# A change to a kernel

A Trainium2 kernel in raw Bass. Each change is traced through the code before it is run; then its result is given, and at the end why.

## The inputs

From the reference program:

~~~python
D_MODEL = 1024
BATCH = 1
SEQ = 512
DEPTH = 1
D_MIX = D_MODEL
D_GROUP = D_MIX // 4
HEAD_DIM = 64
N_HEADS = D_GROUP // HEAD_DIM
Q_BLOCK = 128
RWKV_LORA = 32
CONV_WIDTH = 4
LRU_C = 8.0
RMS_EPS = 1e-6
GN_EPS = 64e-5
N_RWKV_SHIFT = 3 * D_GROUP + 2 * RWKV_LORA
N_IN = 14 * D_GROUP + N_HEADS + 2 * RWKV_LORA
DEPTH_2 = 2
GRID_W = 64
CTX_LEN = 256
N_MIXERS = 4
GROUP_W = D_MODEL // N_MIXERS
MIX_W = N_MIXERS * GROUP_W
N_FOURIER = GROUP_W // HEAD_DIM
N_DIFF = GROUP_W // HEAD_DIM
DIFF_QK = HEAD_DIM // 2
DIFF_V = HEAD_DIM
N_NA = GROUP_W // HEAD_DIM
NA_KH_MAX = 8
NA_KW = 16
N_GMLP = GROUP_W // HEAD_DIM
CHUNK = 128
D_FF = 2816
CONV_W = 3
ROPE_BASE = 10000.0
EPS = 1e-6
IN_W = GROUP_W + 3 * GROUP_W + 3 * GROUP_W + 2 * GROUP_W
_drawn_inputs = setup_inputs
def setup_inputs(seed=0):
    out = dict(first_inputs(seed))
    for name, value in second_inputs(seed + 1).items():
        if name != "x":
            out[name + "_2"] = value
    return out
def setup_inputs(seed=0):
    import zlib
    import numpy as np
    out = dict(_drawn_inputs(seed))
    spreads = {}
    factors = {'rwkv_w2': 8.0,
     'rwkv_a0': 4.527,
     'rwkv_a2': 4.866,
     'rwkv_k_k': 4.205,
     'rwkv_k_a': 3.335,
     'rwkv_ln_g': 4.309,
     'rwkv_ln_b': 8.0,
     'lru_b_a': 8.0,
     'lru_b_x': 8.0,
     'g_mix_2': 8.0,
     'g_ffn_2': 6.663,
     'diff_qn_2': 8.0,
     'diff_kn_2': 8.0,
     'diff_lam_2': 8.0,
     'diff_subln_2': 64.0,
     'na_qn_2': 8.0,
     'na_kn_2': 8.0,
     'na_rpb_2': 64.0,
     'gmlp_norm_2': 8.0,
     'gmlp_b_2': 8.0,
     'ffn_conv_b_2': 7.089}
    for name, (base, spread) in spreads.items():
        noise = np.random.default_rng([zlib.crc32(name.encode()), seed]).standard_normal(out[name].shape)
        drawn = base * np.exp(spread * noise) if base else spread * noise
        out[name] = jnp.asarray(drawn.astype(out[name].dtype))
    for name, factor in factors.items():
        out[name] = (out[name] * factor).astype(out[name].dtype)
    return out
~~~

## The kernel

This version passes the check below. Parts that the changes do not touch are left out, as marked.

~~~python
from contextlib import ExitStack
import numpy as np
import concourse.bass as bass
from concourse import mybir
F32 = mybir.dt.float32
F32R = mybir.dt.float32r
ALU = mybir.AluOpType
ACT = mybir.ActivationFunctionType
AX = mybir.AxisListType.X
ds = bass.ds
P = 128
D = 1024
KD = D // P
S = 512
C = 256
NT = S // P
CT = C // P
MT = NT + CT
G = 256
H = 4
HD = 64
# ... lines 22 to 27 left out
PAD = 4
# ... lines 29 to 33 left out
FQ, FK, SQ, SK, RR, RK, RV, MISC, LX, GATE = 0, 2, 4, 6, 8, 10, 12, 14, 15, 17
# ... lines 35 to 69 left out
DK, DQ, NK, NQ, FO = 0, 2, 4, 6, 8
# ... lines 71 to 75 left out
MOD_ROWS = 32
# ... lines 77 to 111 left out
        self.sem = ctx.enter_context(nc.semaphore(name))
        self.n = 0
        self.base = 0
    def up(self, instruction, by=1):
        instruction.then_inc(self.sem, by)
        self.n += by
        return self.n
def start_phase(K):
    for s in K.signals.values():
        s.base = s.n
def link(eng, signal, instruction):
    eng.wait_ge(signal.sem, signal.up(instruction))
def exp_and_log(act):
    act.preload_act_table_set("natural_log_exp_and_others")
# ... lines 126 to 128 left out
    def _(e):
        e.drain().then_inc(K.met.sem, 1)
        e.wait_ge(K.met.sem, goal)
    @K.block.vector
    def _(e):
        e.drain().then_inc(K.met.sem, 1)
        e.wait_ge(K.met.sem, goal)
    @K.block.scalar
    def _(e):
        e.drain().then_inc(K.met.sem, 1)
        e.wait_ge(K.met.sem, goal)
    @K.block.gpsimd
    def _(e):
        e.drain().then_inc(K.met.sem, 1)
        e.wait_ge(K.met.sem, goal)
    K.met.n = goal
    start_phase(K)
def arena(K, ctx, name, shape, dtype=F32):
    K.serial += 1
    return ctx.enter_context(K.nc.sbuf_tensor(f"{name}_{K.serial}", shape, dtype))
def arena_pair(K, ctx, name, shape):
    return arena(K, ctx, name + "_high", shape, F32R), arena(K, ctx, name + "_low", shape, F32R)
# ... lines 151 to 155 left out
def const(K, name, rows=slice(0, P)):
    if name in CONST:
        a, b = CONST[name]
        return K.cst[rows, a:b]
    a, b = CONST_FIRST[name]
    return K.cst_first[rows, a:b]
def rounded(K, name, n=0):
    at = (("ident", "causal_add", "head_row").index(name) + n) * P
    return K.cst_round[:, at:at + P]
def prm(K, name, col=0, n=1, rows=slice(0, P)):
    a = PRM[name][0] + col
    return K.prm[rows, a:a + n]
def row(K, name, first=0, n=G):
# ... lines 169 to 172 left out
    def _(sp):
        for j in range(RING):
            if j == 1:
                for n in range(4):
                    sp.wait_ge(K.x_slice[n].sem, 16)
                sp.wait_ge(K.signals["loaded"].sem, 32)
            sp.dma_start(K.ring[:, j], K.w_units[j]).then_inc(K.slot_full[j].sem, 16)
        with sp.Fori(0, n_units // RING - 1) as i:
            for j in range(RING):
                sp.wait_ge(K.unit_used.sem, i * RING + j + 1)
                sp.dma_start(K.ring[:, j], K.w_units[ds(i * RING + (j + RING), 1)]
                             .rearrange("u p n -> (u p) n")).then_inc(K.slot_full[j].sem, 16)
        for u in range(n_units - n_units % RING, n_units):
            sp.wait_ge(K.unit_used.sem, u - RING + 1)
            sp.dma_start(K.ring[:, u % RING], K.w_units[u]).then_inc(K.slot_full[u % RING].sem, 16)
def first_norm(K, src, dst, t, rstd, gain):
    square, added, stat, rstd_ready, scaled, high_ready, low_ready = (K.signals[n] for n in (
        "square", "added", "stat", "rstd", "normed", "high_ready", "low_ready"))
    @K.block.scalar
    def _(act):
        exp_and_log(act)
        for k in range(KD):
            if k % 2 == 0:
                act.wait_ge(K.x_slice[k // 2].sem, 16)
            square.up(act.activation(t[:, k, :], src[:, k, 0:S], ACT.Square))
        act.wait_ge(stat.sem, stat.base + 1)
        link(act, K.act_step, act.activation(rstd, K.ps[0][:, :], ACT.Ln, bias=K.eps[:, 0:1], scale=1.0 / D))
        rstd_ready.up(act.activation(rstd, rstd, ACT.Exp, scale=-0.5))
        for k in range(KD):
            act.wait_ge(scaled.sem, scaled.base + k + 1)
            high_ready.up(act.copy(dst[0][:, k, :], t[:, k, :]))
            if k == 3:
                split_high(K, act, 0, 1)
    @K.block.tensor
    def _(pe):
        pe.wait_ge(K.signals["loaded"].sem, K.signals["loaded"].n)
        pe.wait_ge(added.sem, added.base + 1)
        stat.up(pe.matmul(K.ps[0][:, :], const(K, "ones"), rstd, start=True, stop=True))
# ... lines 211 to 229 left out
def finish_norm(K, src, dst, parts, t, rstd, extra=None):
    stat, rstd_ready, scaled, high_ready, low_ready = (K.signals[n] for n in (
        "stat", "rstd", "normed", "high_ready", "low_ready"))
# ... lines 233 to 235 left out
    def _(pe):
        for n, (c0, w, _, _, total, ready, _) in enumerate(parts):
            pe.wait_ge(K.signals["added"].sem, ready)
            stat.up(pe.matmul(banks[n][:, 0:w], const(K, "ones"), total, start=True, stop=True))
        if extra is not None:
            pe.wait_ge(K.signals["added"].sem, extra[1])
            stat.up(pe.matmul(K.ps[7][:, :], const(K, "ones"), extra[0], start=True, stop=True))
        for _ in range(4 - len(parts)):
            pe.matmul(K.ps[5][:, :], const(K, "ones"), table, start=True, stop=True)
    @K.block.scalar
    def _(act):
        for n, (c0, w, _, shift, _, _, eps) in enumerate(parts):
# ... lines 248 to 256 left out
        if extra is not None:
            act.wait_ge(stat.sem, stat.base + len(parts) + 1)
# ... lines 259 to 261 left out
    def _(dve):
        for n, (c0, w, gain, shift, _, _, _) in enumerate(parts):
            dve.wait_ge(rstd_ready.sem, rstd_ready.base + n + 1)
            for k in range(KD):
                scaled.up(dve.scalar_tensor_tensor(t[:, k, c0:c0 + w], src[:, k, c0:c0 + w], gain(k),
                                                   rstd[:, c0:c0 + w], ALU.mult, ALU.mult))
                if n == 0 and k == 5:
                    split_low(K, dve, 0, 1)
            for k in range(KD):
                dve.wait_ge(high_ready.sem, high_ready.base + n * KD + k + 1)
                high = dst[0][:, k, c0:c0 + w].bitcast(F32)
                low_ready.up(dve.scalar_tensor_tensor(dst[1][:, k, c0:c0 + w], t[:, k, c0:c0 + w],
                                                      shift(k), high, ALU.add, ALU.subtract))
def split_moving(K, src, dst, w, units=range(KD)):
    high_ready, low_ready = K.signals["high_ready"], K.signals["low_ready"]
    @K.block.scalar
    def _(act):
        for k in range(KD):
            high_ready.up(act.copy(dst[0][:, k, 0:w], src[:, units[k], 0:w]))
    @K.block.vector
    def _(dve):
        for k in range(KD):
            dve.wait_ge(high_ready.sem, high_ready.base + k + 1)
            low_ready.up(dve.tensor_tensor(dst[1][:, k, 0:w], src[:, units[k], 0:w], dst[0][:, k, 0:w].bitcast(F32),
                                           ALU.subtract))
def split_high(K, act, i, j, guard=True):
# ... lines 288 to 291 left out
    act.copy(K.w_high[:, q % 2], K.ring[:, q % RING]).then_inc(K.high_split.sem, 1)
def split_low(K, dve, i, j):
    q = K.unit + j
    dve.wait_ge(K.high_split.sem, i * RING + (K.high_split.n + j))
    dve.tensor_tensor(K.w_low[:, q % 2], K.ring[:, q % RING], K.w_high[:, q % 2].bitcast(F32),
                      ALU.subtract).then_inc(K.unit_used.sem, 1)
def split_first(K):
    @K.block.scalar
    def _(act):
        split_high(K, act, 0, 0, guard=False)
    K.high_split.n += 1
    @K.block.vector
    def _(dve):
        split_low(K, dve, 0, 0)
# ... lines 306 to 314 left out
def in_turns(eng, count, body, last_apart=False):
# ... lines 316 to 324 left out
    elif turns > 2:
        with eng.Fori(1, turns) as i:
            for j in range(RING):
# ... lines 328 to 336 stand in the diff
                            n == 0, n == KD - 1)
    return mm
def opening_part(K, pe, q, j, moving, s, part, pace=None):
    bank, a, b = ((j, 0, S), (4 + j, S, S + C))[s]
    ready = K.signals[("high_ready", "low_ready")[part]]
    for k in range(KD):
        if pace is not None:
            pe.wait_ge(ready.sem, pace[part] + k + 1)
        high, low = weights(K, q, k)
        mm = pe.matmul(K.ps[bank][:, 0:b - a], high, moving[part][:, k, a:b], start=(k == 0 and part == 0),
                       stop=(k == KD - 1 and part == 1), skip_group_check=True)
# ... lines 348 to 351 left out
def open_latents(K, pe, q, moving, pace):
# ... lines 353 to 355 left out
    opening_part(K, pe, q + 1, 1, moving, 0, 0)
    return opening_part(K, pe, q, 0, moving, 0, 1, pace)
def open_context(K, pe, q, moving, pace):
# ... lines 359 to 365 stand in the diff
    early_lat = gather is not None and with_ctx
    @K.block.tensor
    def _(pe):
        def unit(i, j):
            q, opening = first + j, isinstance(i, int) and i == 0
            if paired and opening and j == 0:
                open_latents(K, pe, q, moving, waits[0])
                opening_part(K, pe, q + 1, 1, moving, 0, 1)
                open_context(K, pe, q, moving, waits[1]).then_inc(K.unit_done.sem, 1)
                return
            if paired and opening and j == 1:
                unit_part(K, pe, q, 1, moving, 1).then_inc(K.unit_done.sem, 1)
                return
            pe.wait_ge(K.unit_used.sem, i * RING + (q + 1))
            if not opening:
                pe.wait_ge(main_free.sem, i * RING + (j + main_free.base + 1 - RING))
# ... lines 382 to 392 stand in the diff
    def _(dve):
        def add(n, entries=range(len(gather or ()))):
            for i in entries:
                total, squares = gather[i][:2]
                dve.wait_ge(square.sem, square.base + n * len(gather) + i + 1)
# ... lines 398 to 404 left out
        def unit(i, j):
            opening = isinstance(i, int) and i == 0
# ... lines 407 to 452 left out
def softmax_attention(K, items, neg_lam=None, beside=None, dve_beside=None, act_beside=None,
                      end=True, slots=2, follows=None):
    n_comp = len(items[0]["scores"])
    scored, max_ready, exped, weighted, turned_up, turned_out, mixed, put = (K.signals[n] for n in (
        "scored", "max_ready", "exped", "weighted", "turned_up", "turned_out", "mixed", "put"))
# ... lines 458 to 460 left out
    with ExitStack() as ctx:
# ... lines 462 to 568 left out
        def _(act):
            def exponentials(t):
                kw = items[t]["kw"]
                if t >= depth:
                    act.wait_ge(turned_up.sem, turned_up.base + t - depth + 1)
                for c in range(n_comp):
                    act.wait_ge(max_ready.sem, max_ready.base + t * n_comp + c + 1)
                    exped.up(act.activation(probs[:, t % depth, c, 0:kw], score_tile(t, c, 0, kw), ACT.Exp,
                                            bias=neg_max[:, t, c:c + 1], accum_out=row_sum[:, t, c:c + 1]))
            def copy_turned(t):
                act.wait_ge(turned_up.sem, turned_up.base + t + 1)
# ... lines 580 to 593 left out
def to_feature_major(K, y, tiles, put):
    turned_up, put_done = K.signals["turned_up"], K.signals["put"]
    @K.block.tensor
    def _(pe):
        for u in range(2):
            for n, m in enumerate(tiles):
                mm = pe.transpose(K.ps[u][:, n * P:n * P + P], y[:, m, u * P:u * P + P], const(K, "ident"))
            turned_up.up(mm)
    @K.block.vector
    def _(dve):
        for u in range(2):
# ... lines 605 to 611 stand in the diff
        i, r = h // 2, slice(64 * (h % 2), 64 * (h % 2) + HD)
        for t in range(NT):
            kw = (t + 1) * P
            q = p[r, FQ + i, PAD + t * P:PAD + t * P + P]
            items.append(dict(
                scores=[[[(q, p[r, FK + i, PAD:PAD + kw], 0, kw),
# ... lines 618 to 624 stand in the diff
        turn(pe, t)
    def dve_beside(dve, t):
        if t == first_pass:
            dve.wait_ge(K.mods_summed.sem, 1)
# ... lines 629 to 636 stand in the diff
    prod = small(0, 128).rearrange("p (l a d) -> p l a d", l=2, a=2)
    dot = small(128, 4).rearrange("p (l a) -> p l a", l=2)
# ... lines 639 to 701 left out
    def normal_act(act, t):
# ... lines 703 to 709 left out
        elif t == 11:
            act.wait_ge(lam_ready.sem, lam_ready.base + 1)
            link(act, K.act_step, act.activation(K.final[:, 0, :], K.final[:, 0, :], ACT.Ln))
# ... lines 713 to 725 stand in the diff
    sp = [[triangle((RR, RR + 1, RK, RK + 1, MISC), b, t) for t in range(NT)] for b in range(2)]
    w = [[triangle((FQ, FQ + 1, FK, FK + 1, RV), b, t) for t in range(NT)] for b in range(2)]
    z_rooms = (RV + 1, LX, LX + 1)
    def z_part(n):
# ... lines 730 to 737 stand in the diff
        return sp_parts[:, h % 2, part, places[t]:places[t + 1]]
    steps = [(h, t) for h in range(H) for t in reversed(range(NT))]
    part_at = {2 * n + 1: k for n, k in enumerate(TILE_ORDER[:6])}
    @K.block.tensor
    def _(pe):
# ... lines 743 to 772 left out
            mixed.up(mm)
        for n in range(len(steps) + 2):
# ... lines 775 to 781 stand in the diff
            if n % NT == 3 and n > NT:
                mix(n // NT - 1)
# ... lines 784 to 788 left out
    def _(act):
# ... lines 790 to 812 left out
        def weigh(n):
            h, t = steps[n]
            act.wait_ge(diff.sem, diff.base + n + 1)
            part = w[h % 2][t]
# ... lines 817 to 823 stand in the diff
            elif n == len(steps):
                split_soft(n - 1)
# ... lines 826 to 832 left out
        split_high(K, act, 0, 0, guard=False)
        act.wait_ge(put.sem, put.base + H)
# ... lines 835 to 837 left out
    def _(dve):
# ... lines 839 to 853 left out
        def differ(n):
            h, t = steps[n]
            dve.wait_ge(summed.sem, summed.base + n + 1)
            if h >= 2 and t == NT - 1:
                dve.wait_ge(mixed.sem, mixed.base + h - 1)
            diff.up(dve.tensor_tensor(w[h % 2][t], z_part(n),
                                      K.ps[2 + n % 2][:, t * P:S], ALU.subtract))
# ... lines 861 to 864 left out
        def low(n):
            k = TILE_ORDER[n]
            dve.wait_ge(high_ready.sem, high_ready.base + n + 1)
            low_ready.up(dve.tensor_tensor(parts[1][:, k, :], p[:, GATE + k, PAD:], parts[0][:, k, :].bitcast(F32),
                                           ALU.subtract))
        for to, name in ((tri_ge, "tri_ge"), (ones, "ones"), (ident, "ident"), (big, "stick_big")):
            dve.tensor_copy(to, const(K, name))
# ... lines 872 to 882 stand in the diff
                output(n // NT - 2)
# ... lines 884 to 893 left out
def recur_and_project(K, pairs, p, v, h, scratch, small):
# ... lines 895 to 898 left out
    mixed, low_ready, projected, act_out, kk_out, normed = (sig[n] for n in (
        "prepared", "soft", "scored", "exped", "weighted", "summed"))
    fox_gate, fox_soft, bonus_up = sig["fox_gate"], sig["fox_soft"], sig["bonus_up"]
    rwkv_ready, turned_up, turned_out = sig["rwkv_ready"], sig["turned_up"], (sig["turned_out"], sig["put"])
# ... lines 903 to 915 left out
    gate, gate_abs, gate_min = p[gate_rows, MISC, PAD:], scratch[gate_rows, 11], low[gate_rows, :]
# ... lines 917 to 929 left out
    rooms = [[scratch[:, n] for n in range(7)],
             [scratch[:, n] for n in range(7, 12)] + [p[:, LX + n, PAD:] for n in range(2)]]
# ... lines 932 to 950 left out
    def first_high(act, n):
# ... lines 952 to 954 left out
        act.copy(K.w_high[:, n % 2], K.ring[:, q % RING]).then_inc(K.high_split.sem, 1)
# ... lines 956 to 964 left out
    def _(pool):
        sig["padded"].up(pool.memset(p[:, :, 0:PAD], 0.0))
        K.loaded_late.up(pool.dma_start(lora, K.lora_dram), 16)
        pool.wait_ge(norm_low.sem, normed_x)
        K.loaded_late.up(pool.dma_start(lru_w, K.lru_w_dram.rearrange("p (a b) -> p a b", a=4)), 16)
# ... lines 970 to 972 left out
        K.pairs_modulated, K.mods_summed, K.mods_copied = 0, sig["mods_summed"], sig["mods_copied"]
# ... lines 974 to 1169 left out
    def _(pool):
        for g in range(NT // 2):
            for lev in range(1, STEPS):
                for b in range(2):
                    n = g * STEPS + lev - 1
                    pool.wait_ge(taken.sem, taken.base + 2 * g + b + 1)
                    if n:
                        pool.wait_ge(m_up[b].sem, m_up[b].base + n)
                    mask = const(K, "level")[:, lev * HD:lev * HD + HD]
                    x_ready[b].up(pool.tensor_tensor(x_mat[b].rearrange("p e i t -> p (e i) t"),
                                                     a_mat[b][:, 0].rearrange("p e i t -> p (e i) t"), four(mask),
                                                     ALU.mult))
# ... lines 1182 to 1510 left out
    K.unit = K.unit_used.n = FIRST_ENTRIES
    K.high_split.n = N1T + len(ORDER)
# ... lines 1513 to 1516 left out
    for _ in range(min(n, MOD_PAIRS - K.pairs_modulated)):
# ... lines 1518 to 1522 left out
        which = int(g >= MOD_PASS[0])
        row_group = g - which * MOD_PASS[0]
        at = MOD_ROWS - 2 - 2 * row_group
# ... lines 1526 to 1545 left out
        mm = pe.matmul(K.ps[6][:, j * MOD_ROWS:(j + 1) * MOD_ROWS], K.mods_by_row[:, which, j * P:j * P + P],
                       const(K, "fold"), start=True, stop=True)
    return mm
def take_modulations(K, dve, which):
    first, groups = ((0, MOD_PASS[0]), (MOD_PASS[0], MOD_PASS[1]))[which]
    bias = prm(K, "b_ada", 0, 2 * 6 * KD)
# ... lines 1552 to 1554 left out
        ins = dve.tensor_tensor(
            mods[:, units, :],
            K.ps[6][:, j * MOD_ROWS:j * MOD_ROWS + 2 * groups].rearrange("p (g s) -> p g s", s=2),
            bias[:, units].unsqueeze(2).to_broadcast([P, groups, 2]), ALU.add)
# ... lines 1559 to 1563 left out
    for layer in range(2):
        for n, (name, at) in enumerate((("g_mix", KD), ("g_ffn", 4 * KD))):
# ... lines 1566 to 1570 left out
def modulated_norm(K, layer, which, with_ctx, h, t, rstd, sums, gain=None, eps=None, extra=None):
    shift = 3 * KD * which
    parts = []
    for s, (c0, w) in enumerate(((0, S), (S, C))[:1 + with_ctx]):
# ... lines 1575 to 1584 left out
def in_blocks(tokens):
    return tokens.rearrange("p (b r c) -> p r b c", b=NT, c=16)
# ... lines 1587 to 1590 left out
    first = jobs[0][0]
    def square(dve, n):
        u, c0, w = jobs[n]
# ... lines 1594 to 1612 left out
        u, c0, w = jobs[n]
# ... lines 1614 to 1620 left out
    first, base = K.unit, K.unit_done.base
# ... lines 1622 to 1706 left out
def differential_attention(K, layer, ctx_out, p, v, y, h, sq, rs):
    items = []
# ... lines 1709 to 1721 left out
    lat_done, bank_free, squared = (K.signals[n] for n in ("lat_done", "bank_free", "square"))
    first, done_base = K.unit, K.unit_done.base
# ... lines 1724 to 1736 left out
    def pe_beside(pe, t):
        if t < n_pieces:
# ... lines 1739 to 1742 left out
            if t:
                pe.wait_ge(bank_free.sem, bank_free.base + t)
# ... lines 1745 to 1751 left out
        elif t < n_pieces + n_jobs:
            pe.wait_ge(bank_free.sem, bank_free.base + t)
            total(pe, t - n_pieces)
    def dve_beside(dve, t):
# ... lines 1756 to 1765 left out
        if t == n_pieces - 1:
            dve.wait_ge(bank_free.sem, bank_free.base + n_pieces)
# ... lines 1768 to 1771 left out
    def act_beside(act, t):
        if t < n_pieces:
# ... lines 1774 to 1776 left out
            else:
                wait_piece(act, t)
                bank_free.up(act.copy(p[:, NK + j, S:S + C], bank[:, 0:C]))
        elif t < n_pieces + n_jobs:
# ... lines 1781 to 1787 stand in the diff
            for m in tiles:
                for hd in (2 * pair, 2 * pair + 1):
# ... lines 1790 to 1794 left out
                    items.append(dict(
                        scores=[[[(q, *part)] for part in keys]], kw=len(local) * P + C, tiles=[*local, NT, NT + 1],
                        bias=None if m >= NT else bias[:, hd, (0, 1, 1, 2)[m], :],
                        v=lambda t, hd=hd: v[:, t, G + hd * HD:G + hd * HD + HD], out=y2[:, m, hd * HD:hd * HD + HD]))
    bank_up, bank_free, z_ready = (K.signals[n] for n in ("bank_up", "bank_free", "z_ready"))
# ... lines 1800 to 1802 left out
    n_tiles = MT if ctx_out else NT
    parts = [(0, NT, S)] + ([(NT, MT, C)] if ctx_out else [])
    uses = [("features", 0, 0, 0), ("features", 0, 0, 2), ("tokens", 0, 0, 0),
            ("features", 1, 0, 0), ("features", 1, 0, 2), ("tokens", 1, 0, 0)]
    if ctx_out:
        uses += [("features", 0, 1, 0), ("tokens", 0, 1, 0), ("features", 1, 1, 0), ("tokens", 1, 1, 0)]
# ... lines 1809 to 1814 stand in the diff
        return ap.unsqueeze(2).to_broadcast([P, H, HD])
    def pe_beside(pe, t):
        if t >= len(uses):
            return
        kind, n, part, tile = uses[t]
        first, last, w = parts[part]
# ... lines 1821 to 1824 left out
        pe.wait_ge(bank_free.sem, bank_free.base + t)
        if kind == "features":
            for e in range(2):
                c0 = (first + tile + e) * P
# ... lines 1829 to 1836 left out
        elif kind == "gate":
            if n == 0:
                pe.wait_ge(uv_summed.sem, uv_summed.base + 1 + n_tiles)
            mm = pe.matmul(bank[:, 0:n_tiles * HD], ws[:, n], uv[:, 0:n_tiles, G + n * HD:G + n * HD + HD],
                           start=True, stop=True)
        else:
            src = uv if kind == "turn_uv" else y
            if kind == "turn_y" and n == part == 0:
                pe.wait_ge(y_summed.sem, y_summed.base + 1 + n_tiles)
# ... lines 1846 to 1849 left out
    def dve_beside(dve, t):
# ... lines 1851 to 1864 left out
        if 5 <= t < 5 + n_tiles:
            m = t - 5
            if m == 0:
# ... lines 1868 to 1873 stand in the diff
        first, last, w = parts[part]
        dve.wait_ge(bank_up.sem, bank_up.base + t + 1)
# ... lines 1876 to 1895 left out
    def act_beside(act, t):
        if t == 0:
            uv_squared.up(act.activation(squares[:, 0:n_tiles, :], uv[:, 0:n_tiles, G:2 * G], ACT.Square))
        for at, summed, rstd, n in ((1, uv_summed, uv_rstd, 0), (3, y_summed, y_rstd, 1)):
# ... lines 1900 to 1904 left out
        if t == 2:
            act.wait_ge(K.signals["put"].sem, K.signals["put"].base)
            y_squared.up(act.activation(squares[:, 0:n_tiles, :], y[:, 0:n_tiles, :], ACT.Square))
        if t < len(uses) and uses[t][0] == "tokens":
# ... lines 1909 to 1915 stand in the diff
    spans = [(0, S)] + ([(S, C)] if with_ctx else [])
    first = K.unit
# ... lines 1918 to 1920 left out
    with ExitStack() as ctx:
        hid = arena(K, ctx, "hidden", [P, KF, S + C])
        inner = ctx.enter_context(ExitStack())
# ... lines 1924 to 1931 left out
        put, ctx_put, high_ready, low_ready, out_done, ctx_out_done = (K.signals[n] for n in (
# ... lines 1933 to 1936 left out
        def _(pe):
            def unit(i, j):
                q, opening = first + j, isinstance(i, int) and i == 0
# ... lines 1940 to 1956 left out
        def _(act):
# ... lines 1958 to 1961 left out
            def unit(i, j):
# ... lines 1963 to 1965 left out
                if isinstance(i, int) and (i, j) == (TURNS - 1, 2):
                    act.wait_ge(K.conv_step.sem, products + 10 * i + 5)
                    act.copy(mv[0][0][:, :, 0:W], hidden(0)).then_inc(high_ready.sem, 1)
            in_turns(act, 2 * KF, unit, True)
            split_high(K, act, TURNS - 1, RING + 1)
            act.copy(mv[1][0][:, :, 0:W], hidden(1)).then_inc(high_ready.sem, 1)
        @K.block.vector
        def _(dve):
            def convolve(i, j):
# ... lines 1975 to 1980 left out
                for tap in range(3):
                    if tap:
                        dve.wait_ge(K.conv_step.sem, i * STEPS + (K.conv_step.base + at + tap))
# ... lines 1984 to 2022 left out
        square, gathered, added = (K.signals[n] for n in ("square", "gathered", "added"))
        first, half, more = K.unit, KF // 2, layer == 0
        gather = layer == 0
# ... lines 2026 to 2169 left out
        def _(sp):
            stored = K.signals["stored"]
            for a, b in ((0, 4), (4, 5), (5, 6), (6, 7), (7, 8)):
                sp.wait_ge(put.sem, put.base + b)
                stored.up(sp.dma_start(out[:, a:b], K.xT[:, a:b, 0:S]), 16)
            sp.wait_ge(stored.sem, stored.n)
# ... lines 2176 to 2185 left out
def build(nc, dram):
    with ExitStack() as ctx:
        K = Kit()
        K.nc, K.serial, K.unit = nc, 0, 0
        K.signals = {n: Signal(nc, ctx, n) for n in SIGNALS}
        K.met, K.unit_used, K.loaded_late = (K.signals[n] for n in ("met", "unit_used", "loaded_late"))
        K.unit_done, K.high_split = K.signals["unit_done"], K.signals["high_split"]
        K.act_step, K.dve_step, K.conv_step = (K.signals[n] for n in ("act_step", "dve_step", "conv_step"))
        K.slot_full = [Signal(nc, ctx, f"slot_full{j}") for j in range(RING)]
        K.na_values = nc.dram_tensor("na_values", (S, G), F32).ap()
        K.w_units, K.lru_w_dram, K.lora_dram = dram["w_units"], dram["lru_w"], dram["lora"]
        sb = lambda name, shape: ctx.enter_context(nc.sbuf_tensor(name, shape, F32))
        K.psum = ctx.enter_context(nc.psum_tensor("psum", [P, 8 * S], F32))
        K.ps = [K.psum[:, j * S:(j + 1) * S] for j in range(8)]
        K.ring = sb("ring", [P, RING, KD * P])
        K.xT = sb("xT", [P, KD, S + C])
        K.w_high, K.w_low = arena_pair(K, ctx, "unit", [P, 2, KD * P])
        K.cst = sb("constants", [P, width(CONST)])
        K.prm = sb("parameters", [P, NPRM])
        K.rows = sb("row_parameters", [P, NROW - ROWS_FIRST])
        K.sums = sb("sums", [P, S + C])
        K.final = sb("final", [P, 2, KD])
        K.x_slice = [K.signals[f"x_slice{n}"] for n in range(4)]
        K.mods = sb("mods", [P, 2, 6 * KD, 2])
        K.gains = sb("gains", [P, 2, 2, 2, KD])
        scal = sb("scalars", [P, 8])
        K.eps, K.gn_eps, K.one, K.half, K.minus_half, K.eps_squared = (scal[:, j:j + 1] for j in range(6))
# ... lines 2213 to 2223 left out
        def _(act):
            for n in range(4):
                K.x_slice[n].up(act.dma_start(K.xT[:, 2 * n:2 * n + 2, 0:S], dram["x"][:, 2 * n:2 * n + 2]), 16)
            for dst, src in ((K.cst[:, :], dram["constants"]), (K.prm[:, :], dram["parameters"])):
                loaded.up(act.dma_start(dst, src), 16)
        @K.block.gpsimd
        def _(pool):
            for at, value in ((K.eps, EPS), (K.gn_eps, GN_EPS), (K.one, 1.0), (K.half, HALF),
                              (K.minus_half, -HALF), (K.eps_squared, EPS * EPS)):
                pool.memset(at, value)
            pool.memset(K.cond[:, :, :], 0.0)
        stream_weights(K, N_UNITS)
        @K.block.tensor
        def _(pe):
            pe.sem_inc(K.unit_done.sem, 1)
# ... lines 2239 to 2241 left out
        def _(pool):
            for n in range(4):
                pool.wait_ge(K.x_slice[n].sem, 16)
            pool.wait_ge(loaded.sem, loaded.n)
            for dst, src in ((K.cst_first[:, :], dram["constants_first"]),
                             (K.rows[:, :], dram["row_parameters"][:, ROWS_FIRST:]),
                             (K.rows_first[:, :], dram["row_parameters"][:, 0:ROWS_FIRST])):
                K.loaded_rest.up(pool.dma_start(dst, src), 16)
        sums, plain = first_block(K, dram)
# ... lines 2251 to 2253 left out
def first_block(K, dram):
    with ExitStack() as ctx:
# ... lines 2256 to 2259 left out
        small = lambda at, n, rows=slice(0, P): K.sums[rows, at:at + n]
        with ExitStack() as room:
            pairs = [arena(K, room, n, [P, 2, S]) for n in (
                "log_decay", "cum_log_decay", "rate", "kk", "rwkv_t0", "rwkv_t1", "rwkv_t2")]
            with ExitStack() as inner:
                h = arena_pair(K, inner, "h", [P, KD, S])
# ... lines 2266 to 2284 stand in the diff
        @K.block.scalar
        def _(act):
            act.wait_ge(x_again.sem, x_again.n)
# ... lines 2288 to 2290 left out
        lat = lambda n: K.xT[:, n, 0:S]
        one = lambda n: 1.0
        gather = [(K.sums[:, 0:S], lat_squares, lat, lambda n: K.final[:, 0, n:n + 1], main_free),
# ... lines 2294 to 2298 left out
def gated(p, group):
    def put(dve, u, psum, r=slice(0, P), c=slice(0, S)):
        gate = p[r, GATE + 2 * group + u, PAD + c.start:PAD + c.stop]
        return dve.tensor_tensor(gate, psum, gate, ALU.mult)
    return put
# ... lines 2304 to 2311 left out
def mixers(K, layer, ctx_out, dram, sums, plain):
    late, tables = K.loaded_late, K.signals["loaded_tables"]
    with ExitStack() as ctx:
        p = arena(K, ctx, "p", [P, N2F, S + C])
# ... lines 2316 to 2321 stand in the diff
        h = arena_pair(K, inner, "h", [P, KD, S + C])
        with ExitStack() as rope_room:
# ... lines 2324 to 2332 left out
            def _(pool):
                pool.wait_ge(stat.sem, stat.n)
                tables.up(pool.dma_start(rope[:, :, :], dram["rope"]), 16)
# ... lines 2336 to 2344 left out
            if ctx_out:
                project(K, 4, True, *feature(DK), h, waits, paired=True, beside=finish_x)
            else:
                project(K, 2, True, *feature(DK), h, waits, paired=True)
# ... lines 2349 to 2352 left out
        def _(pool):
            for e in range(2):
                for tile in range(NT):
                    for at, c0, n in ((0, 8 + 16 * tile, 16),) if tile < 3 else ((0, 0, 8), (8, 56, 8)):
                        to = K.na_values.rearrange("(t m e c) f -> c t e m f", t=NT, m=NT, e=2)[at:at + n, tile, e]
                        moved.up(pool.dma_start(to, v[e * HD + c0:e * HD + c0 + n, 0:NT, G:2 * G]), 16)
            pool.wait_ge(moved.sem, moved.n)
            moved.up(pool.dma_start(values, K.na_values.rearrange("(t p) f -> p t f", p=P)), 16)
        all_projected = K.unit_done.base + 6
        differential_attention(K, layer, ctx_out, p, v, y, h, sq, rs)
# ... lines 2363 to 2374 stand in the diff
            late.up(pool.dma_start(dft[:, :, :], dram["dft"]), 16)
            for table, src in ((ws[:, :, :], dram["gmlp_ws"][:, layer]),
                               (bias[:, :, :, :], dram["na_bias"][:, layer])):
                tables.up(pool.dma_start(table, src), 16)
        start_phase(K)
# ... lines 2380 to 2397 stand in the diff
            return dve.scalar_tensor_tensor(x, bank[:, :], m, x, ALU.mult, ALU.add)
# ... lines 2399 to 2411 stand in the diff
def width(table):
    return max(b for _, b in table.values())
# ... lines 2414 to 2541 left out
def kernel(**inputs):
# ... lines 2543 to 2546 left out
    dram = {n: nc.dram_tensor(f"in_{n}", v.shape, F32, kind="ExternalInput").ap() for n, v in arrays.items()}
    dram["out"] = nc.dram_tensor("out_x", (P, KD, S), F32, kind="ExternalOutput").ap()
# ... lines 2549 to 2552 left out
~~~

## The check

Each version is built for the chip and then run in the instruction-level simulator with its race detector on. The run must end, and the outputs must be finite and agree with the reference within bounds. A version can fail by a data race, a semaphore race, a deadlock, NaN or inf, wrong values, a read of memory that it has not written, or a refusal by the build. The simulator fills memory that was never written with NaN and refuses most reads of bytes that still belong to an earlier tile.

## Change 1, to the kernel above

~~~diff
--- before.py
+++ after.py
@@ -328,9 +328,11 @@
                 body(i, j)
     for j in range(rest):
         body(turns, j)
-def unit_part(K, pe, q, j, moving, s, pace=None, order=range(KD)):
+def unit_part(K, pe, q, j, moving, s, pace=None, order=range(KD), between=None):
     bank, a, b = ((j, 0, S), (4 + j, S, S + C))[s]
     for n, k in enumerate(order):
+        if n == 1 and between is not None:
+            between(pe)
         if pace is not None:
             pe.wait_ge(K.signals["low_ready"].sem, pace + n + 1)
         mm = three_products(pe, K.ps[bank][:, 0:b - a], weights(K, q, k), tuple(m[:, k, a:b] for m in moving),
@@ -359,7 +361,7 @@
     opening_part(K, pe, q, 0, moving, 1, 0, pace)
     return opening_part(K, pe, q, 0, moving, 1, 1, pace)
 def project(K, count, with_ctx, evac_main, evac_ctx, moving, waits=None, paired=False, gather=None, beside=None,
-            end=True, order=range(KD)):
+            end=True, order=range(KD), between=None):
     main_free, ctx_free, lat_done = (K.signals[n] for n in ("main_free", "ctx_free", "lat_done"))
     square, gathered, added = (K.signals[n] for n in ("square", "gathered", "added"))
     first = K.unit
@@ -382,11 +384,11 @@
                 if with_ctx:
                     pe.wait_ge(ctx_free.sem, i * RING + (j + ctx_free.base + 1 - RING))
             paces = waits if waits and opening and j == 0 else (None, None)
-            mm = unit_part(K, pe, q, j, moving, 0, paces[0], order)
+            mm = unit_part(K, pe, q, j, moving, 0, paces[0], order, between if opening and j == 0 else None)
             if early_lat:
                 lat_done.up(mm)
             if with_ctx:
-                mm = unit_part(K, pe, q, j, moving, 1, paces[1])
+                mm = unit_part(K, pe, q, j, moving, 1, paces[1], order)
             mm.then_inc(K.unit_done.sem, 1)
         in_turns(pe, count, unit)
     @K.block.vector
@@ -605,7 +607,10 @@
             dve.wait_ge(turned_up.sem, turned_up.base + u + 1)
             put_done.up(put(dve, u, K.ps[u][:, 0:len(tiles) * P]))
     meet(K)
-def forgetting_attention(K, p, v, y, put, recurrent, small):
+def forgetting_output(p, t, first, n):
+    at = PAD + t % 2 * G + first
+    return p[:, RK + t // 2, at:at + n]
+def forgetting_attention(K, p, v, recurrent, small):
     turn, turned, normalise, normal_act = finish_recurrence(K, p, recurrent, small)
     items = []
     for h in range(H):
@@ -618,7 +623,7 @@
                           (rounded(K, "head_row", h), K.fox_gate[:, 0:kw], 0, kw),
                           (rounded(K, "ident"), rounded(K, "causal_add"), t * P, P)]]],
                 kw=kw, tiles=range(t + 1), bias=None,
-                v=lambda m, h=h: v[:, m, h * HD:h * HD + HD], out=y[:, t, h * HD:h * HD + HD]))
+                v=lambda m, h=h: v[:, m, h * HD:h * HD + HD], out=forgetting_output(p, t, h * HD, HD)))
     first_pass = 2 * MOD_PASS[0] - len(PAIR_AT)
     def pe_beside(pe, t):
         modulation_pairs(K, pe, t < first_pass or first_pass + 2 <= t < len(items))
@@ -629,8 +634,8 @@
             K.mods_copied.up(dve.tensor_copy(K.mods_by_row[:, 0, :], K.ps[7][:, :]))
         normalise(dve, t)
         turned(dve, t)
-    softmax_attention(K, items, None, pe_beside, dve_beside, normal_act)
-    to_feature_major(K, y, range(NT), put)
+    softmax_attention(K, items, None, pe_beside, dve_beside, normal_act, end=False)
+    start_phase(K)
 def finish_recurrence(K, p, recurrent, small):
     y, spare, v_tok, bonus = recurrent
     stats, stats2 = small(672, NT * H), small(688, NT * H)
@@ -713,13 +718,17 @@
             act.activation(K.final[:, 0, :], K.final[:, 0, :], ACT.Exp, scale=0.5)
             lam_exped.up(act.activation(dot, dot, ACT.Exp))
     return turn, turned, normalise, normal_act
-def stick_breaking_attention(K, ctx, p, v, out, parts):
+def stick_rooms(K, ctx):
+    return (arena(K, ctx, "stick_e", [P, 2, S]), arena(K, ctx, "stick_constants", [P, 4, P], F32R),
+            arena(K, ctx, "stick_soft_parts", [P, 2, 2, sum(S - t * P for t in range(NT))], F32R))
+def stick_breaking_attention(K, rooms, p, v, out, parts, put_forgetting):
     scored, zed, softp, summed, diff, weighed, mixed, put = (K.signals[n] for n in (
         "scored", "exped", "soft", "summed", "prepared", "weighted", "mixed", "put"))
     high_ready, low_ready, mods_turned, mods_taken = (K.signals[n] for n in (
         "high_ready", "low_ready", "mod_turned", "mod_copied"))
     split_high_up, split_low_up = K.signals["stick_high"], K.signals["stick_low"]
-    e = arena(K, ctx, "stick_e", [P, 2, S])
+    turned_up = K.signals["turned_up"]
+    e, exact, sp_parts = rooms
     def triangle(units, b, t):
         unit, first = ((units[2 * b], 0), (units[2 * b + 1], 0), (units[4], 2 * P * b), (units[2 * b + 1], 3 * P))[t]
         return p[:, unit, PAD + first:PAD + first + S - t * P]
@@ -730,8 +739,6 @@
         t = steps[n][1]
         return p[:, z_rooms[n % 3], PAD + t * P:PAD + S]
     places = [sum(S - j * P for j in range(t)) for t in range(NT + 1)]
-    sp_parts = arena(K, ctx, "stick_soft_parts", [P, 2, 2, places[NT]], F32R)
-    exact = arena(K, ctx, "stick_constants", [P, 4, P], F32R)
     tri_ge, ones, ident, big = (exact[:, n, :] for n in range(4))
     def sp_part(n, part):
         h, t = steps[n]
@@ -775,7 +782,13 @@
             if n < len(steps):
                 scores(n)
             modulation_pairs(K, pe, n % 2 == 0)
-            if n == 0:
+            if n == 1:
+                pe.wait_ge(put.sem, put.base)
+                for u in range(2):
+                    for t in range(NT):
+                        mm = pe.transpose(K.ps[5 - u][:, t * P:t * P + P], forgetting_output(p, t, u * P, P),
+                                          const(K, "ident"))
+                    turned_up.up(mm)
                 mods_turned.up(turn_modulations(K, pe, 0))
             if n >= 2:
                 sums(n - 2)
@@ -817,7 +830,6 @@
             weighed.up(act.activation(part, part, ACT.Exp))
         def high(k):
             high_ready.up(act.copy(parts[0][:, k, :], p[:, GATE + k, PAD:]))
-        exp_and_log(act)
         for n in range(len(steps) + 3):
             if n < len(steps):
                 soft(n)
@@ -872,11 +884,14 @@
         for n in range(len(steps) + 2):
             if 1 <= n <= len(steps):
                 split_rest(n - 1)
+            if n >= 2:
+                differ(n - 2)
             if n < len(steps):
                 soft(n)
-            if n >= 2:
-                differ(n - 2)
             if n == 1:
+                for u in range(2):
+                    dve.wait_ge(turned_up.sem, turned_up.base + u + 1)
+                    put_forgetting(dve, u, K.ps[5 - u][:, :])
                 dve.wait_ge(mods_turned.sem, mods_turned.base + 1)
                 mods_taken.up(take_modulations(K, dve, 0))
             if n % NT == 0 and n > NT:
@@ -1781,7 +1796,14 @@
             root(act, t - n_pieces, bank_free)
     softmax_attention(K, items, K.neg_lam[:, layer:layer + 1], pe_beside, dve_beside, act_beside, end=False)
     used_units(K, 6, True)
-def neighbourhood_attention(K, layer, ctx_out, p, v, uv, y, y2, z, odd, bias, dft, ws, squares, stats):
+OUT_UNITS = (FO, FO + 1, DK, DK + 1, NK, NK + 1, DQ, DQ + 1)
+OUT_ORDER = (0, 1, 6, 7, 2, 3, 4, 5)
+def out_high(K, act, p, y_parts, k, w):
+    K.signals["high_ready"].up(act.copy(y_parts[0][:, k, 0:w], p[:, OUT_UNITS[k], 0:w]))
+def out_low(K, dve, p, y_parts, k, w):
+    K.signals["low_ready"].up(dve.tensor_tensor(y_parts[1][:, k, 0:w], p[:, OUT_UNITS[k], 0:w],
+                                                y_parts[0][:, k, 0:w].bitcast(F32), ALU.subtract))
+def neighbourhood_attention(K, layer, ctx_out, p, v, uv, y, y2, z, odd, bias, dft, ws, squares, stats, y_parts):
     items = []
     for tiles in (range(NT), range(NT, MT))[:1 + ctx_out]:
         for pair in range(H // 2):
@@ -1809,6 +1831,15 @@
     uses += [("gate", hd, 0, 0) for hd in range(H)]
     uses += [("turn_uv", u, part, 0) for u in range(2) for part in range(len(parts))]
     uses += [("turn_y", u, part, 0) for u in range(2) for part in range(len(parts))]
+    high_ready, low_ready = K.signals["high_ready"], K.signals["low_ready"]
+    last_use = {k: max(i for i, use in enumerate(uses) if use[:2] == (kind, k % 2))
+                for kind, ks in (("tokens", (0, 1)), ("turn_uv", (6, 7)), ("turn_y", (2, 3))) for k in ks}
+    free = max(i for i, use in enumerate(uses) if use[0] == "gate") + 1
+    split_at, at = {}, free
+    for k in OUT_ORDER[:6]:
+        at = max(at, last_use[k] + 1)
+        split_at[at] = k
+        at += 1
     def heads(ap):
         return ap.rearrange("p m (h d) -> p m h d", d=HD)
     def per_head(ap):
@@ -1868,6 +1899,9 @@
                 dve.wait_ge(y_rstd.sem, y_rstd.base + 1)
             xh = y[:, m, :].rearrange("p (h d) -> p h d", d=HD)
             y_summed.up(dve.tensor_tensor(xh, xh, per_head(stats[:, 1, m, :]), ALU.mult))
+        if t - 1 in split_at:
+            dve.wait_ge(high_ready.sem, high_ready.base + OUT_ORDER.index(split_at[t - 1]) + 1)
+            out_low(K, dve, p, y_parts, split_at[t - 1], n_tiles * P)
         if t >= len(uses):
             return
         kind, n, part, tile = uses[t]
@@ -1909,7 +1943,45 @@
             w = parts[uses[t][2]][2]
             act.wait_ge(bank_up.sem, bank_up.base + t + 1)
             z_ready.up(act.copy(odd[:, 0:w // 2 - 1], bank[:, w // 2 + 1:w]))
-    softmax_attention(K, items, None, pe_beside, dve_beside, act_beside, slots=4, follows=K.signals["normed"])
+        if t in split_at:
+            act.wait_ge(bank_free.sem, bank_free.base + last_use[split_at[t]] + 1)
+            out_high(K, act, p, y_parts, split_at[t], n_tiles * P)
+    softmax_attention(K, items, None, pe_beside, dve_beside, act_beside, slots=4, follows=K.signals["normed"], end=False)
+    start_phase(K)
+    turned_up, turned_out, put = (K.signals[n] for n in ("turned_up", "turned_out", "put"))
+    def turn_output(pe):
+        pe.wait_ge(put.sem, put.base)
+        for u in range(2):
+            for m in range(NT):
+                mm = pe.transpose(K.ps[1 + u][:, m * P:m * P + P], y2[:, m, u * P:u * P + P], const(K, "ident"))
+            turned_up.up(mm)
+        if ctx_out:
+            for u in range(2):
+                for m in range(CT):
+                    mm = pe.transpose(K.ps[3][:, (CT * u + m) * P:(CT * u + m) * P + P],
+                                      y2[:, NT + m, u * P:u * P + P], const(K, "ident"))
+            turned_up.up(mm)
+    @K.block.vector
+    def _(dve):
+        for u in range(2):
+            dve.wait_ge(turned_up.sem, turned_up.base + u + 1)
+            ins = dve.tensor_copy(p[:, NK + u, 0:S].rearrange("p (r b c) -> p r b c", b=NT, c=16),
+                                  in_blocks(K.ps[1 + u][:, :]))
+            if not ctx_out:
+                turned_out.up(ins)
+        if ctx_out:
+            dve.wait_ge(turned_up.sem, turned_up.base + 3)
+            for u in range(2):
+                turned_out.up(dve.tensor_copy(p[:, NK + u, S:S + C], K.ps[3][:, u * C:u * C + C]))
+        for n in (6, 7):
+            dve.wait_ge(high_ready.sem, high_ready.base + n - 5)
+            out_low(K, dve, p, y_parts, OUT_ORDER[n], n_tiles * P)
+    @K.block.scalar
+    def _(act):
+        for n in (6, 7):
+            act.wait_ge(turned_out.sem, turned_out.base + n - 5)
+            out_high(K, act, p, y_parts, OUT_ORDER[n], n_tiles * P)
+    return turn_output
 def feed_forward(K, layer, with_ctx, sums, out):
     W = S + C if with_ctx else S
     conv, gate_done = K.signals["conv"], K.signals["silu"]
@@ -2266,19 +2338,22 @@
                 split_first(K)
                 first_norm(K, K.xT, h, main(0, KD), v[:, 0, :], lambda k: prm(K, "norm_g", k))
                 recurrent = recur_and_project(K, pairs, p, v, h, scratch, small)
-            y = arena(K, room, "y", [P, NT, G])
-            forgetting_attention(K, p, v[:, :, 0:G], y, gated(p, 0), recurrent, small)
+            forgetting_attention(K, p, v[:, :, 0:G], recurrent, small)
+        put = K.signals["put"]
+        forgotten = put.n
         @K.block.gpsimd
         def _(pool):
+            pool.wait_ge(put.sem, forgotten)
             for dst, src in ((K.xT[:, :, 0:S], dram["x"]), (K.xT[:, :, S:S + C], dram["ctx"])):
                 K.signals["x_again"].up(pool.dma_start(dst, src), 16)
-        parts = arena_pair(K, ctx, "y", [P, KD, S])
         x_again, main_free, added = (K.signals[n] for n in ("x_again", "main_free", "added"))
         pace = K.signals["low_ready"].n
         with ExitStack() as room:
-            stick_breaking_attention(K, room, p, v[:, :, G:2 * G], gated(p, 1), parts)
+            rooms = stick_rooms(K, room)
+            parts = arena_pair(K, room, "y", [P, KD, S])
+            stick_breaking_attention(K, rooms, p, v[:, :, G:2 * G], gated(p, 1), parts, gated(p, 0))
         lat_squares, plain_squares, ctx_squares = (arena(K, ctx, "squares", [P, 2, w]) for w in (S, S, C))
-        plain = arena(K, ctx, "plain_sum", [P, S])
+        plain = p[:, GATE + 6, PAD:]
         @K.block.vector
         def _(dve):
             dve.wait_ge(x_again.sem, x_again.n)
@@ -2316,6 +2391,8 @@
         v = arena(K, ctx, "v", [P, MT, 4 * P])
         uv = arena(K, ctx, "uv", [P, MT, 4 * P])
         y = arena(K, ctx, "y", [P, MT, G])
+        with ExitStack() as later:
+            y_low = arena(K, later, "y_low", [P, KD, S + C], F32R)
         sq = arena(K, ctx, "head_squares", [P, 2, S])
         rs = arena(K, ctx, "head_rstd", [P, 2, S])
         inner = ctx.enter_context(ExitStack())
@@ -2363,12 +2440,14 @@
         inner.close()
         inner = ctx.enter_context(ExitStack())
         dft = arena(K, inner, "dft", [P, NT, S])
-        bias = arena(K, inner, "bias", [P, H, 3, 2 * P])
-        ws = arena(K, inner, "gmlp_ws", [P, H, P])
         z = arena(K, inner, "fourier_z", [P, NT, 2 * P])
         odd = arena(K, inner, "fourier_odd", [P, S // 2])
-        y2 = arena(K, inner, "y2", [P, MT, G])
+        ws = arena(K, inner, "gmlp_ws", [P, H, P])
+        squares = arena(K, inner, "squares", [P, MT, G])
         stats = arena(K, inner, "head_stats", [P, 2, MT, H])
+        bias = arena(K, inner, "bias", [P, H, 3, 2 * P])
+        y2 = v[:, :, 0:G]
+        h = arena(K, inner, "y_high", [P, KD, S + C], F32R), y_low
         @K.block.gpsimd
         def _(pool):
             pool.wait_ge(K.unit_done.sem, all_projected)
@@ -2380,18 +2459,8 @@
         @K.block.vector
         def _(dve):
             dve.wait_ge(tables.sem, tables.n)
-        with ExitStack() as room:
-            squares = arena(K, room, "squares", [P, MT, G])
-            neighbourhood_attention(K, layer, ctx_out, p, v, uv, y, y2, z, odd, bias, dft, ws, squares, stats)
-        def put_unit(first, c0):
-            return lambda dve, u, psum: dve.tensor_copy(p[:, first + u, c0:c0 + psum.shape[1]], psum)
-        def put_blocks(dve, u, psum):
-            return dve.tensor_copy(p[:, NK + u, 0:S].rearrange("p (r b c) -> p r b c", b=NT, c=16), in_blocks(psum))
-        to_feature_major(K, y2, range(NT), put_blocks)
-        if ctx_out:
-            to_feature_major(K, y2, range(NT, MT), put_unit(NK, S))
-        inner.close()
-        h = arena_pair(K, ctx, "y", [P, KD, S + C])
+        pace = K.signals["low_ready"].n
+        turn_output = neighbourhood_attention(K, layer, ctx_out, p, v, uv, y, y2, z, odd, bias, dft, ws, squares, stats, h)
         def lat(dve, u, bank):
             x = at_unit(K.xT, u, 0, S)
             m = K.mods[:, layer, ds(u + 2 * KD, 1), 0:1].rearrange("p a b -> p (a b)")
@@ -2399,13 +2468,13 @@
         def cnt(dve, u, bank):
             x = at_unit(K.xT, u, S, S + C)
             return dve.scalar_tensor_tensor(x, bank[:, 0:C], K.mods[:, layer, u + 2 * KD, 1:2], x, ALU.mult, ALU.add)
-        split_moving(K, p, h, S + C if ctx_out else S, (FO, FO + 1, DK, DK + 1, NK, NK + 1, DQ, DQ + 1))
         main_free, ctx_free, added = (K.signals[n] for n in ("main_free", "ctx_free", "added"))
         squares = v[:, :, :].rearrange("p m f -> p (m f)")[:, 0:2 * (S + C)].rearrange("p (n c) -> p n c", n=2)
         one = lambda n: 1.0
         gather = [(K.sums[:, 0:S], squares[:, :, 0:S], lambda n: K.xT[:, n, 0:S], one, main_free),
                   (K.sums[:, S:S + C], squares[:, :, S:S + C], lambda n: K.xT[:, n, S:S + C], one, ctx_free)][:1 + ctx_out]
-        project(K, KD, ctx_out, lat, cnt, h, (K.signals["low_ready"].base,) * 2, gather=gather, end=False)
+        project(K, KD, ctx_out, lat, cnt, h, (pace, None), gather=gather, end=False, order=OUT_ORDER,
+                between=turn_output)
     if ctx_out:
         return [(K.sums[:, 0:S], added.n - 1), (K.sums[:, S:S + C], added.n)]
     return [(K.sums[:, 0:S], added.n)]
~~~

### Trace

**1. Hunks in order.**
- `unit_part`, `project`: `between` is called at n == 1 of the opening unit; the context part takes `order`.
- `forgetting_output`: results go to p units RK, RK+1. `y`, `to_feature_major` and the closing meet go.
- `stick_rooms`: e, exact and sp_parts are allocated before `parts`.
- Stick PE: at n == 1 it waits `put.base`, transposes into banks 5 and 4, then turns modulations into bank 6.
- Stick ACT: the table preload goes. Stick DVE: `differ` precedes `soft`; the forgetting gate is applied at n == 1.
- Neighbourhood: output splitting (high, low) moves into the beside functions; `turn_output` uses banks 1, 2, 3.
- `first_block`: the pool waits `forgotten`; `plain` becomes p unit GATE+6; `parts` is freed early.
- `mixers`: `y_low` is reserved and freed after y, the rooms are reordered, y2 is v[:, :, 0:G], and `h` is y_high with y_low.

**2. RK reuse.** t = 0..3 writes unit RK + t//2 at columns t%2*256, so two units of 512. Do stick triangles destroy them before the transposes? `sp[1]` uses RK, RK+1; head 1 starts at step 4. `soft(4)` needs `scored` of step 4, which PE issues after the n == 1 transposes. The Trainium skill's TensorE page has matmuls completing in program order, so that semaphore covers them. Whether recurrence code still reads RK during forgetting lies in lines left out.

**3. Transpose data and banks.** PE waits `put.base`, the count at the end of forgetting, so all 16 outputs are written. Banks 5 and 4 receive 4 × 128 columns each. DVE waits base+1 and base+2 before reading. The first `mix` comes at n = 7. PE at n = 7 has issued sums(5), which needs DVE splits made after the n == 1 read. Scores 0 and 1 precede the `put` wait; their banks and those of the attention tail are not printed. Exps of the last item precede its transposes and product on PE, so score banks are drained by then.

**4. DVE swap.** Can `differ(n-2)` before `soft(n)` lock up? It needs sums(n-2), which PE issues after scores(n). Those need at most older bank releases: with two score banks, soft(n-2), already done by DVE. sums(n-2) needs split_rest(n-2), done at DVE trip n-1. For n = 2: split_rest(0) ran at n = 1. At the end, n = 17, differ(15) needs split_rest(15) at n = 16. No cycle.

**5. ACT `high` at n = 1.** `part_at` is {1, 3, 5, 7, 9, 11} → TILE_ORDER[0:6]. If TILE_ORDER[0] were 0 or 1, ACT would read p GATE+0 or +1 while DVE gates it at its own n == 1, with no printed wait between. TILE_ORDER and the call site are left out. From n = 3 on, the ACT `weigh` chain can wait on `diff`, which DVE raises after the gating. This stays an open risk that the printed lines do not prove.

**6. First-block rooms.** pairs: 7 × 4096 = 28672 bytes. Rooms: e 4096, exact 2048, sp_parts 2·2·1280·4 = 20480, total 26624, inside pairs. parts then covers 26624..59392, where forgetting's softmax buffers may have been. PE order protects what PE read. Small DVE-read statistics there are less clear for an early ACT `high`; their places are not printed. Squares (4096 + 4096 + 2048 = 10240) later land over rooms, below 26624, so the freed `parts` survives into the projection.

**7. xT reload and plain.** The pool waits `put.sem >= forgotten`, the final forgetting output; this takes the place of the closing meet. `plain` at GATE+6 is written by projection gathers after all splits of the moving operand. It outlives its context, as the old arena did. With p starting the context, its offset is 23·516·4 = 47472 plus the pad. If N2F is 10, the mixers' 30720 of p and 12288 of v put uv at 43008..55296 of their own room; uv is projected after the norm that reads plain. The norm's temporary `t` is not shown.

**8. y_low overlay.** y_low is 8·768·4 = 24576 from the end of y. Over it: sq and rs 0..8192, dft ..16384, z ..20480, odd ..21504, ws ..23552, squares 23552..29696. Is anything live overwritten? The first low comes after `free`, past every gate; tokens and features finished earlier, and ws has been consumed. Unit 7 reaches 1024 bytes into squares, whose two uses start at t = 0 and 2. stats and bias lie above.

**9. bias DMA.** It waits only for `all_projected`. After rs: dft 8192, z 4096, odd 1024, ws 2048, squares 6144, stats 192, then bias 21696..33984, inside the old h pair of 49152. Differential buffers after h are untouched by it. y_high, 33984..58560, is written only from t = 10.

**10. Split schedule.** Without context there are 14 uses and `free` = 10: 10→0, 11→1, 12→6, 13→7, 14→2, 15→3. The last low needs DVE t = 16 with 16 items. Does the loop reach it? The forgetting `pe_beside` tests `t < len(items)`, which suggests calls past the last item; the loop itself is left out. With context: 14→0, 15→1, 16→6, 18→7, 20→2, 22→3; the last low is at t = 23 of 24 items. ACT waits bank_free for `last_use + 1`, matching PE's numbering. ACT at t needs only DVE uses below t, and DVE at t needs highs up to t-1: no cycle.

**11. y2 and turn_output.** y2 uses differential columns 0:256 of v; neighbourhood items read from G up. An output follows its own `mixed`, after every differential matmul on PE. Final transposes wait `put.base`. DVE copies NK and raises turned_out, ACT makes highs 6 and 7 (base+1, base+2), and DVE makes lows 7 and 8. PE waits pace+8 before finishing unit 0, so banks 1, 2, 3 are read before units 1..3 write them. PE's wait at n == 0 needs low 1 only, so it reaches `between` without a cycle. The context part follows all eight lows. Squares over v are written after unit 0, hence after the transposes.

**12. Space and operands.** Mixer attention grows by 24576 − 6144 = 18432; the total cannot be formed. The new transposes are fp32 SBUF to PSUM and the reads are DVE's, which is legal. The removed preload follows Ln and Exp in the same set.

**13. Weighing.** No printed line proves a fault. The riskiest access is ACT's first `high` beside the forgetting gate; only the unseen TILE_ORDER could close it. For the RK reuse, the `scored` chain closes the overwrite. The new waits replace the removed meets consistently elsewhere. The forecast is a pass with real doubt, a data race being the main alternative.

Verdict before the run: it passes the check (chance of passing: 57 in 100).

### Result

The version passed the check. It also gave the right result on a Trainium2 chip.

## Why change 1 passed

A near version failed with a data race:

~~~text
RaceCondition: Single-core race (core 0)
WRITE(h_high_41) without proper synchronization with prior op READ(plain_sum_33) which is PE instruction #2150, but this WRITE is only synchronized with PE instructions through #2148.
Prior Instruction I-4486 :  PE Matmult wait:S[added]>=3 out=[dt.float32@psum_set+3584:[[4096, 128], [1, 512]]] in=[dt.float32@plain_sum_33_set:[[512, 128], [1, 512]], dt.float32@constants_set+128:[[896, 128], [1, 128]]] start_tensor_calc=True stop_tensor_calc=True tile_size=(128, 128) tile_position=(0, 0)  update:S[stat]++1
[cut]
~~~

From that version to this one:

~~~diff
--- before.py
+++ after.py
@@ -2354,5 +2354,5 @@
             stick_breaking_attention(K, rooms, p, v[:, :, G:2 * G], gated(p, 1), parts, gated(p, 0))
         lat_squares, plain_squares, ctx_squares = (arena(K, ctx, "squares", [P, 2, w]) for w in (S, S, C))
-        plain = arena(K, ctx, "plain_sum", [P, S])
+        plain = p[:, GATE + 6, PAD:]
         @K.block.vector
         def _(dve):
~~~

The easiest place to break is the life of `plain`. It is summed in `first_block` but read in the next block's norm, after its room is released and reused. In `finish_norm` PE first issues one matmul per part, then `stat.up(pe.matmul(K.ps[7][:, :], const(K, "ones"), extra[0], ...))`. ACT handles the parts first; its wait on `stat.base + len(parts) + 1` comes only after them. The high copies of the parts are therefore not ordered after the extra matmul.

The near version had `plain = arena(K, ctx, "plain_sum", [P, S])`, and the message shows `h_high_41` laid over it. The write is synchronized with PE only through #2148, while #2150, reading `plain_sum_33`, is still open.

`plain = p[:, GATE + 6, PAD:]` moves the sum away from those bytes. Counted from the start of `p`, it lies at 47488..49536. The next block's room starts 20064 bytes lower, so there it lies at 67552..69600, in `rs` (65536..69632), below `h`. `rs[:, 0, :]` is written by ACT's Ln only after the wait on `stat.base + len(parts) + 1`, and the rest of `rs` after the norm. The exact start of the rooms is not printed, so this placement is likely; the run shows no race. The deciding rule, that bytes overlaid by another engine's write need a wait covering the last reader, comes from the message.

The trace in hindsight. The forecast was right. Step 7 gave the offset of `plain` in `p`, but did not name `rs`, which covers it in the next block. It did not name the threat the near version met, `h` high copies released before the extra matmul, so the reason is only partly reached. The recounted figures hold: 47472, 26624, 59392, 18432 and both split schedules. Steps 2, 3, 5, 6, 7 and 10 rest in part on left-out lines. The pass settles, for the simulator, the `TILE_ORDER` doubt of step 5, the early statistics of step 6, the norm's `t` of step 7 and the loop length of step 10.

To carry over. When a buffer outlives its room and is read in the next phase, find which new tile covers its bytes and check that the first write there waits for that last read, not just for earlier matmuls of the same group.
